# A change to a kernel

A Trainium2 kernel in raw Bass. Each change is traced through the code before it is run; then its result is given, and at the end why.

## The inputs

From the reference program:

~~~python
D_MODEL = 2048
BATCH = 1
SEQ = 256
DEPTH = 2
D_FOURIER = D_MODEL // 2
FOURIER_GROUPS = 8
FOURIER_GROUP_DIM = D_FOURIER // FOURIER_GROUPS
V_HEAD_DIM = 128
D_ATTN = D_MODEL // 2
N_HEADS = D_ATTN // V_HEAD_DIM
QK_NOPE_DIM = 128
QK_ROPE_DIM = 64
QK_HEAD_DIM = QK_NOPE_DIM + QK_ROPE_DIM
Q_LORA_RANK = D_MODEL // 4
KV_LORA_RANK = D_MODEL // 8
D_MIX = D_FOURIER + D_ATTN
IN_SPLITS = (D_FOURIER, D_FOURIER, Q_LORA_RANK, KV_LORA_RANK, QK_ROPE_DIM, D_ATTN)
D_IN = sum(IN_SPLITS)
ROPE_THETA = 10000.0
Q_BLOCK = 128
NORM_EPS = 1e-6
DEEPNORM_ALPHA = (2 * DEPTH) ** 0.25
DEEPNORM_BETA = (8 * DEPTH) ** -0.25
EPS = 1e-6
POOL_WINDOWS = (2, 4, 8, 16)
POOL_GROUPS = len(POOL_WINDOWS)
POOL_WIDTH = D_MODEL // 2
POOL_GC = POOL_WIDTH // POOL_GROUPS
DSA_HEADS = 16
DSA_HEAD_DIM = 64
DSA_WIDTH = DSA_HEADS * DSA_HEAD_DIM
IDX_HEADS = 16
IDX_DIM = 64
DSA_MAX_TOPK = 256
SWA_Q_HEADS = 32
SWA_KV_HEADS = 4
SWA_HEAD_DIM = 64
SWA_WIDTH = SWA_Q_HEADS * SWA_HEAD_DIM
def setup_inputs(seed=0):
    out = dict(first_inputs(seed))
    for name, value in second_inputs(seed + 1).items():
        if name != "x":
            out[name + "_2"] = value
    return out
def setup_inputs(seed=0):
    import zlib
    import numpy as np
    out = dict(_drawn_inputs(seed))
    spreads = {}
    factors = {'b_ada': 4.751,
     'q_norm': 8.0,
     'w_q_b': 3.031,
     'kv_norm': 8.0,
     'even_norm_2': 3.85,
     'even_pool_scale_2': 8.0,
     'even_q_gain_2': 8.0,
     'even_k_gain_2': 8.0,
     'odd_norm_2': 8.0,
     'odd_q_gain_2': 8.0,
     'odd_k_gain_2': 8.0,
     'odd_sinks_2': 34.63}
    for name, (base, spread) in spreads.items():
        noise = np.random.default_rng([zlib.crc32(name.encode()), seed]).standard_normal(out[name].shape)
        drawn = base * np.exp(spread * noise) if base else spread * noise
        out[name] = jnp.asarray(drawn.astype(out[name].dtype))
    for name, factor in factors.items():
        out[name] = (out[name] * factor).astype(out[name].dtype)
    return out
~~~

## The kernel

This version passes the check below. Parts that the changes do not touch are left out, as marked.

~~~python
import math
from collections import Counter
from contextlib import ExitStack
import numpy as np
import concourse.bass as bass
from concourse import mybir
F32 = mybir.dt.float32
F32R = mybir.dt.float32r
I32 = mybir.dt.int32
ALU = mybir.AluOpType
ACT = mybir.ActivationFunctionType
AX = mybir.AxisListType
D = 2048
S = 256
KT = D // 128
# ... lines 16 to 21 left out
NSTG = 9
# ... lines 23 to 26 left out
SLACK = 4
# ... lines 28 to 38 left out
        self.free = [(b, ()) for b in bufs]
# ... lines 40 to 43 left out
class Plan:
# ... lines 45 to 48 left out
        self.jobs = []
# ... lines 50 to 70 left out
        self.mod = {}
# ... lines 72 to 80 left out
    def step(self, kind, **s):
        self.order.append((kind, s))
        return s
# ... lines 84 to 119 left out
    def prep(self, job):
        slot, free = self.stgs.get()
        while not self.starting and slot >= NSTG:
            self.retired.extend(free)
            slot, free = self.stgs.get()
# ... lines 125 to 136 left out
    def run(self):
        n = len(self.jobs)
        held, weights = [], 0
# ... lines 140 to 149 left out
        for i in range(n + AHEAD):
# ... lines 151 to 170 left out
            while weights > AHEAD or self.starting and len(held) > AHEAD:
                j = held.pop(0)
                done(j)
                if j["mode"] in ("split", "raw"):
                    weights -= 1
    def group(self, cols, units, post, pre=None, late=None, early=None, final=False):
        g = {}
        n = sum(c[2] for c in cols)
        for q in range(8):
            src, at = [], 0
            for (w, c0, m) in cols:
                src.append((at, m, w, 2 * q, c0))
                at += m
            def body(job, q=q):
# ... lines 185 to 190 left out
                self.step("mm", q=q, mm0=g.get("mm0"), early=early if here else None, pair=g["pair"], free=g["free"] if q == 0 else (), split=job["split"],
                          hi=job["hi"], slot=job["slot"], units=units, h=[self.y_early[q]] * 2 if here else [self.h[2 * q], self.h[2 * q + 1]],
                          h_hi=[self.h_hi[2 * q], self.h_hi[2 * q + 1]] if job.get("fresh") else None)
                self.his.put(job["hi"], tok)
                self.stgs.put(job["slot"], tok)
# ... lines 196 to 203 left out
            self.jobs.append(dict(mode="split", src=src, n=n, mm=body, pre=pre if q == 0 else late if q == 3 else None,
                                  post=done if q == 7 else None, final=final and q == 7))
    def direct(self, split, nk, src, units, base, post, Tk, pre=None):
        g = {}
        nq = nk // 2
        for q in range(nq):
            def body(job, q=q):
# ... lines 211 to 214 left out
                self.step("direct", q=q, nk=nk, pair=g["pair"], free=free, ld=job["ld"], split=job.get("split"), lat=Tk["lat"],
                          hi=job.get("hi"), slot=job["slot"], units=units, base=base)
                if split:
                    self.his.put(job["hi"], tok)
                self.stgs.put(job["slot"], tok)
# ... lines 220 to 223 left out
            self.jobs.append(dict(mode="split" if split else "raw", src=src(q), n=sum(x[1] for x in src(q)), mm=body, pre=pre if q == 0 else None,
                                  post=done if q == nq - 1 else None))
    def ada(self, l, c0, n):
        st, out = {}, []
        per = 1024 // n
        for q in range(KT // per):
            def body(job, q=q):
                free = ()
                if q == 0:
                    st["a"], free = self.accs.get()
                    st["t"] = [None, None]
                prev = list(st["t"])
                for i in range(per):
                    st["t"][i] = self.tick("ada")
                self.step("ada", slot=job["slot"], per=per, n=n, q=q, a=st["a"], free=free, prev=prev, ld=job["ld"])
                self.stgs.put(job["slot"], st["t"][per - 1])
            def fin():
                f = c0 // 128
                acc = st["t"][per - 1]
                mm = None
                if c0 < 2 * D:
                    b, fr = self.now(self.banks)
                    mm = self.tick("ada_mm")
# ... lines 247 to 254 stand in the diff
                        b, fr = self.now(self.banks)
                        mm, u = self.tick("ada_mm"), self.tick("gate_row")
                        gg = c0 // 512 + g - 8
                        self.step("ada_row", bank=b, free=fr, n=n, per=per, a=st["a"], acc=acc, mm=mm, g=g, gg=gg,
                                  r=48 * l + f + 4 * g, gate_free=self.gate_free[gg])
                        self.gate[gg] = u
                        self.banks.put(b, u)
                self.accs.put(st["a"], mm)
            src = (0, n, f"w_ada{l}", per * q, c0)
            out.append(dict(mode="ada", src=[src], n=n, dve=body, post=fin if q == KT // per - 1 else None))
# ... lines 265 to 271 stand in the diff
                        st["shift"] = job
                        if q == 0:
                            st["bank"], st["free"] = self.now(self.banks)
                        return
                    other = st["shift"]
                    mm = self.tick("adap_mm")
                    self.step("adap", q=q, bank=st["bank"], free=st["free"] if q == 0 else (),
                              slots=[other["slot"], job["slot"]], ld=[other["ld"], job["ld"]])
# ... lines 280 to 299 stand in the diff
            toks = self.xn[q // 2]
            b, fr = self.now(self.banks)
            mm = self.tick("tr_mm")
# ... lines 303 to 309 stand in the diff
            self.h[2 * q] = self.h[2 * q + 1] = c
            self.tmps.put(i, c)
    def ln(self, x, post=None):
        s = dict(mv=self.small(4), v=self.small(2), y=self.small(2), nb=self.small(1), t=self.small(2), nbt=self.tick("nb"))
        self.step("ln", x=x, post=post, **s)
        self.norm = dict(how="ln", ready=s["nbt"], y=s["y"], mv=s["mv"], nb=s["nb"], nm=post["nm"] if post else None)
    def rms(self, sst, ss, nss):
        y, yt = self.small(2), self.tick("rms_y")
        self.step("rms", sst=sst, ss=ss, nss=nss, v=self.small(2), y=y, t=self.small(2), yt=yt)
        self.norm = dict(how="rms", ready=yt, y=y)
# ... lines 320 to 323 left out
    def mod_h(self, l, qs):
        self.transposed("mod", l, qs)
        self.mod_free = self.h[2 * qs[-1]]
    def post_norm(self, l):
        tk = [self.tick("post_norm") for _ in range(4)]
        s = dict(l=l, ln=self.ln_in, x=self.x[1, 3], mv=self.small(4), v=self.small(2), y=self.small(2), t=self.small(2),
# ... lines 330 to 333 left out
        else:
            s["ss"] = self.small(4)
            for _ in range(4):
# ... lines 337 to 340 left out
    def gate_post(self, l, blocks):
        def post(pair, mm):
            if blocks[-1] == KT - 1:
# ... lines 344 to 351 left out
        def gate(pair, mm):
            free = []
            for j in range(2):
# ... lines 355 to 359 left out
                free.append(pr)
# ... lines 361 to 373 left out
    def y_rest(self):
        self.drain()
        self.pbuf.free = [f for f in self.pbuf.free if f[0] != 3]
# ... lines 377 to 379 left out
        for k in range(KT):
            self.z[k] = None
    def out_post(self, l, g):
        def post(pair, mm, mm0=None):
            free = []
            for t in range(2):
# ... lines 386 to 388 left out
                if l < 2:
                    i, ifree = self.now(self.tmps)
                    x, st = self.tick("out_x"), self.tick("out_stat")
# ... lines 392 to 418 left out
    def mla(self, l):
# ... lines 420 to 444 left out
        def rope(dst, x, name):
            yield
            yield
            b, fr = yield from self.take(self.banks)
# ... lines 449 to 457 left out
        def latents():
            yield
            yield
            b, fr = yield from self.take(self.banks)
# ... lines 462 to 494 left out
        def fourier(g):
            b, fr = yield from self.take(self.banks)
# ... lines 497 to 505 left out
            b, fr = yield from self.take(self.banks)
# ... lines 507 to 516 left out
            b, fr = yield from self.take(self.banks)
# ... lines 518 to 558 left out
        def heads(h):
# ... lines 560 to 566 left out
            P, D, ex = [None, None], [None, None], [None, None]
# ... lines 568 to 578 left out
            for n in range(2):
                D[n] = self.tick("prob")
                self.step("prob", buf=P[n], ss=ss[n], ri=self.small(2), ex=ex[n])
            for _ in range(SLACK):
                yield
            for n in range(2):
                b, fr = yield from self.take(self.banks)
                mm = self.tick("pt_mm")
                self.step("pt_mm", bank=b, free=fr, buf=P[n], d=D[n])
# ... lines 588 to 595 left out
                b, fr = yield from self.take(self.banks)
                mm = self.tick("av_mm")
                self.step("av_mm", h=h + n, bank=b, free=fr, buf=i, c=c, v=Tk["v", h // 2])
# ... lines 599 to 609 left out
    def softmax_heads(self, kind, h, Tk, qtok, ktok, ttok, rq, mask, zb):
# ... lines 611 to 613 left out
        mm = self.tick("sm_mm")
        self.step("sm_mm", layer=kind, h=h, banks=[b0, b1], free=[f0, f1], q=qtok, k=ktok)
        yield
        L, nm, nmx, ss, es, ex, d = ([None, None] for _ in range(7))
# ... lines 618 to 625 left out
        for n in range(2):
            es[n] = self.small(2) if kind == "odd" else None
            ex[n] = self.tick("sm_exp")
            self.step("sm_exp", layer=kind, h=h + n, buf=L[n], nm=nm[n], ss=ss[n], es=es[n], nmx=nmx[n])
        yield
# ... lines 631 to 637 stand in the diff
        for n in range(2):
            b, fr = yield from self.take(self.banks)
            mm = self.tick("smt_mm")
            self.step("smt_mm", bank=b, free=fr, buf=L[n], d=d[n])
            self.rbuf.put(L[n], mm)
# ... lines 643 to 648 left out
        b, fr = yield from self.take(self.banks)
        mm = self.tick("sv_mm")
        self.step("sv_mm", layer=kind, h=h, bank=b, free=fr, bufs=pt, c=c, v=Tk["v"])
# ... lines 652 to 658 left out
    def head_rinv(self, nb, qbase, qtoks, v, out):
        b, fr = yield from self.take(self.banks)
        mm = None
        for k in range(nb):
            while not self.sqbuf.free or ("q", k) not in qtoks:
                yield
            i, ifree = self.sqbuf.get()
            a = self.tick("qsq")
# ... lines 667 to 672 stand in the diff
            yield
        n = 4 * nb
        a = self.tick("rinv_in")
        self.step("rinv_in", bank=b, n=n, v=v, mm=mm)
        self.banks.put(b, a)
# ... lines 678 to 684 left out
    def k_norm(self, parts, sq, raw, gq, gk, Tk, second=False):
        for n, (so, ko, wo) in enumerate(parts):
            yield
            yield
            b, fr = yield from self.take(self.banks)
            mm = self.tick("kn_sum")
            self.step("kn_sum", bank=b, free=fr, so=so, sq=sq[n])
# ... lines 692 to 714 left out
    def even(self):
        w, l = "even_w_in", 2
        Tk, arf = {}, []
        def begin():
            arf.extend(self.ar)
# ... lines 720 to 723 left out
        def iq_post(j):
            def post(pair, mm):
                for m in range(2):
                    Tk["iq", 2 * j + m] = self.tick("iq_out")
                self.step("iq_out", pair=pair, mm=mm, dst=IQ + 4 * j * S, free=tuple(arf), sig="iq_out")
# ... lines 729 to 738 left out
        def value_iw(vi):
            yield
            yield
            b, fr = yield from self.take(self.banks)
            mm = self.tick("vi_mm")
            self.step("vi_mm", bank=b, free=fr, vi=vi)
# ... lines 745 to 805 left out
        def pooling(g):
            b, fr = yield from self.take(self.banks)
# ... lines 808 to 814 left out
            b, fr = yield from self.take(self.banks)
# ... lines 816 to 832 left out
    def odd(self):
        w, l = "odd_w_in", 3
        Tk, arf, tm = {}, [], {}
        qr = [{} for _ in range(4)]
        def begin():
            arf.extend(self.ar)
# ... lines 839 to 841 left out
        def kv_post(pair, mm):
            r = [self.tick("k3_out") for _ in range(2)]
            s = [self.tick("k3_sq") for _ in range(2)]
# ... lines 845 to 850 left out
        def q_post(j):
            def post(pair, mm):
# ... lines 853 to 855 left out
                self.step("iq_out", pair=pair, mm=mm, dst=IQ + 4 * j * S, free=tuple(arf), sig="q3_out")
# ... lines 857 to 860 left out
        def heads(j):
            while ("k", 1) not in Tk:
                yield
            for h in range(8 * j, 8 * j + 8, 2):
                self.start(self.softmax_heads("odd", h, Tk, Tk["q", h // 2], Tk["k", h // 16], [tm[h], tm[h + 1]], qr[j], None,
# ... lines 866 to 871 left out
    def interleave(self, n0, extra, n1, some):
        body = self.jobs[n0:]
        del self.jobs[n0:]
        out, e = [], 0
        for i, j in enumerate(body):
            due = some * (i + 1) / n1 if i < n1 else some + (len(extra) - some) * (i + 1 - n1) / (len(body) - n1)
            while e < len(extra) and e < due:
                out.append(extra[e])
                e += 1
            out.append(j)
        out += extra[e:]
        self.jobs.extend(out)
    def lead(self, first, trans, layer):
        n = len(self.jobs)
        begin = layer()
        def lead():
            first()
# ... lines 889 to 891 left out
        def more(q):
# ... lines 893 to 895 left out
            if q == 5:
                self.zw = self.h[KT - 1]
        self.jobs[n]["first"] = lead
        for q in range(8):
            self.jobs[n + q]["fresh"] = True
        for q in range(1, 6):
            self.jobs[n + q]["pre"] = lambda q=q: more(q)
        return n
    def whole(self):
        self.banks.get()
        self.banks.put(0, ("ca", 1))
        begin0 = self.mla(0)
        first, rest = self.jobs[0:24], self.jobs[24:]
# ... lines 909 to 934 stand in the diff
            self.banks.put(b, self.tick("bias"))
        def setup():
            b1, f1 = self.banks.get()
            self.banks.put(b1, self.tick("vec"))
            b2, f2 = self.banks.get()
            self.banks.put(b2, self.tick("buckets", 2))
            b3, f3 = self.banks.get()
# ... lines 942 to 949 stand in the diff
        ex = []
        for c0 in (2 * D, 2 * D + 1024):
            ex += self.ada(0, c0, 1024)
        for c0 in (0, 1024, D, D + 1024):
            ex += self.ada(1, c0, 1024)
# ... lines 955 to 958 left out
        n1 = self.lead(norm1, lambda qs: self.mod_h(1, qs), lambda: self.mla(1))
        self.w_out(1, "w_out1")
        ex = []
        for c0 in (2 * D, 2 * D + 1024):
            ex += self.ada(1, c0, 1024)
# ... lines 964 to 973 left out
        self.lead(norm3, lambda qs: self.transposed("on", None, qs), self.odd)
# ... lines 975 to 978 left out
def unit(kind, bk, off, c0, n=128, t=0):
    return dict(kind=kind, bk=bk, off=off, c0=c0, n=n, t=t)
# ... lines 981 to 998 left out
SEM = {}
def build(nc, A):
    with ExitStack() as ctx:
        def sb(name, shape, dt=F32):
            return ctx.enter_context(nc.sbuf_tensor(name, shape, dt))
# ... lines 1004 to 1011 left out
        with ExitStack() as same:
            stg = [same.enter_context(nc.sbuf_tensor(f"stg{i}", [128, 2, 512], F32)) for i in range(NSTG)]
            AR = same.enter_context(nc.sbuf_tensor("AR", [128, 14080], F32))
# ... lines 1015 to 1017 left out
        X = sb("X", [128, 2, D])
        Hh = sb("Hh", [128, KT, S], F32R)
        Hl = sb("Hl", [128, KT, S], F32R)
        with ExitStack() as same:
            Z = same.enter_context(nc.sbuf_tensor("Z", [128, KT, S], F32))
        ZL = sb("ZL", [128, KT, S], F32R)
        GT = sb("GT", [128, D])
        AC = sb("AC", [128, D])
        TMP = [sb(f"TMP{i}", [128, 512]) for i in range(2)]
        for whole, tiles in ((AR, stg), (ARL, wlo)):
            tiles += [whole[:, 3072 + i * 1024:4096 + i * 1024].rearrange("p (k n) -> p k n", k=2) for i in range(EXTRA)]
        RX = sb("RX", [128, 768])
        CZ = RX[:, 0:512].rearrange("p (k n) -> p k n", k=16)
# ... lines 1031 to 1043 left out
        BCL = sb("BCL", [128, 96])
        CA = sb("CA", [128, 16])
        MOD = sb("MOD", [128, 32])
# ... lines 1047 to 1056 left out
        scr = nc.dram_tensor("r_scratch", [64, 384], F32, kind="Internal").ap()
        cst = A["consts"]
        XN = Z[:, :, :].rearrange("p k s -> p (k s)").rearrange("p (t n) -> p t n", t=2)
        weights = {f"w_ada{l}": A["w_ada"][l] for l in range(2)}
        for l in range(2):
            for n in ("w_in", "w_q_b", "w_kv_b", "w_out"):
                weights[f"{n}{l}"] = A[n][l]
        for n in ("even_w_in", "even_w_out", "odd_w_in", "odd_w_out"):
            weights[n] = A[f"{n}_2"][0]
# ... lines 1066 to 1078 left out
        def acc_of(s, i):
            return AC[:, s["a"] * 1024 + i * s["n"]:s["a"] * 1024 + (i + 1) * s["n"]]
        def staged(s, i):
            t = stg[s["slot"]]
# ... lines 1083 to 1104 left out
        def sync(e):
            q = Queue(e)
            e.dma_start(ROWS[0:16, :], A["c"].rearrange("a (k p) -> (a k) p", p=128)).then_inc(SEM["c_landed"], 16)
            e.dma_start(IDN[:, :], cst[:, 0:128]).then_inc(SEM["c_landed"], 16)
            for t in range(2):
                e.dma_start(X[:, t, :], A["x"][0, t * 128:(t + 1) * 128, :]).then_inc(SEM["x_landed"], 16)
            for kind, s in plan.order:
                if kind == "load":
# ... lines 1113 to 1119 stand in the diff
                            dst = stg[slot][:, :, :].rearrange("p k n -> p (k n)")
                            src = weights[w][k * 128:(k + 1) * 128, c0:c0 + n]
                        e.dma_start(dst, src).then_inc(SEM[f"landed{slot}"], 16)
                elif kind == "out" and s["l"] == 3 and s["g"] == 3:
                    t = s["t"]
# ... lines 1125 to 1129 left out
        def gpsimd(e):
            q = Queue(e)
            e.dma_start(BRW[:, :], A["b_ada"].rearrange("l (b p) -> (l b) p", p=128)).then_inc(SEM["brw_landed"], 16)
            for dst, src in (
# ... lines 1134 to 1137 left out
                e.dma_start(dst, src).then_inc(SEM["const_landed"], 16)
            for place, n, src in (("qn", 8, A["q_norm"]), ("kvn", 4, A["kv_norm"]), ("ps", 8, A["even_pool_scale_2"]),
                                  ("en", 16, A["even_norm_2"]), ("on", 16, A["odd_norm_2"])):
                at = PLACE[place]
                e.dma_start(ROWS[at:at + n, :], src.rearrange("l (b p) -> (l b) p", p=128)).then_inc(SEM["rows_landed"], 16)
            for name in ("even_q_gain_2", "even_k_gain_2", "odd_q_gain_2", "odd_k_gain_2"):
                at = PLACE[name]
                for h in range(2):
                    src = cst[0:1, 4608:4672] if name.startswith("even") and h == 0 else A[name]
                    e.dma_start(ROWS[at:at + 1, 64 * h:64 * h + 64], src).then_inc(SEM["rows_landed"], 16)
# ... lines 1148 to 1150 left out
            def toeplitz(dst, h0, n):
                src = bass.AP(scr.tensor, h0 * 384, [[1, 128], [384, n], [1, 256]])
                e.dma_start(dst.rearrange("p (h j) -> p h j", h=n), src).then_inc(SEM["toep_landed"], 16)
            for kind, s in plan.order:
                if kind == "setup":
# ... lines 1156 to 1163 left out
                elif kind == "ln_load":
                    q.wait_ge(s["scores"])
                    for o, v in ((0, A["ln_g"]), (D, A["ln_b"])):
                        src = bass.AP(v.tensor, s["l"] * D, [[0, 128], [1, D]])
                        e.dma_start(ar(o, D), src).then_inc(SEM["ln_landed"], 16)
# ... lines 1169 to 1187 left out
        def tensor(e):
# ... lines 1189 to 1191 left out
            def mm(out, l, r, start, stop):
                return e.matmul(out, l, r, start=start, stop=stop, skip_group_check=True)
            for kind, s in plan.order:
                if "bank" in s and kind != "setup":
                    B = PB[s["bank"]]
                if kind == "mm":
# ... lines 1198 to 1201 left out
                    for kk in range(2) if s["h_hi"] else ():
# ... lines 1203 to 1205 left out
                        for u in s["units"]:
                            b = PM[2 * s["pair"] + u["bk"]]
                            first = k == 0 and u["bk"] not in opened
# ... lines 1209 to 1241 left out
                    for kk in () if s["h_hi"] or s["mm0"] else range(2):
# ... lines 1243 to 1245 left out
                        for u in s["units"]:
                            b = PM[2 * s["pair"] + u["bk"]]
                            first = k == 0 and u["bk"] not in opened
                            opened.add(u["bk"])
                            wh, wl = (W[:, kk, u["c0"]:u["c0"] + u["n"]] for W in (H, L))
                            if u["kind"] == "A":
                                out = b[0:u["n"], u["off"]:u["off"] + S]
                                mm(out, wh, xh[:, kk, :], first, False)
                                mm(out, wh, xl[:, kk, :], False, False)
                                ins = mm(out, wl, xh[:, kk, :], False, k == KT - 1)
                            else:
                                out = b[:, u["off"]:u["off"] + u["n"]]
                                tk = slice(u["t"] * 128, u["t"] * 128 + 128)
                                mm(out, xh[:, kk, tk], wh, first, False)
                                mm(out, xh[:, kk, tk], wl, False, False)
                                ins = mm(out, xl[:, kk, tk], wh, False, k == KT - 1)
                    ins.then_inc(SEM["mm"], 1)
                elif kind == "direct" and s["split"] is None:
# ... lines 1264 to 1266 left out
                    W = stg[s["slot"]]
                    ins = None
                    for kk in range(2):
                        k = 2 * s["q"] + kk
                        opened = set()
                        for u in s["units"]:
                            b = PM[2 * s["pair"] + u["bk"]]
                            first = k == 0 and u["bk"] not in opened
                            opened.add(u["bk"])
                            x = ar(LAT + (s["base"] + k) * S, S)
                            a = W[:, kk, u["c0"]:u["c0"] + 128]
                            if u["kind"] == "A":
                                ins = mm(b[:, u["off"]:u["off"] + S], a, x, first, k == s["nk"] - 1)
                            else:
                                a = bass.AP(a.tensor, a.offset, [list(a.ap[0]), [256, 2], [1, 128]])
                                ins = mm(b[:, u["off"]:u["off"] + 256], x[:, u["t"] * 128:u["t"] * 128 + 128], a,
                                         first, k == s["nk"] - 1)
                    ins.then_inc(SEM["mm"], 1)
                elif kind == "direct":
# ... lines 1286 to 1288 left out
                    H, L = whi[s["hi"]], wlo[s["slot"]]
                    ins = None
                    for kk in range(2):
                        k = 2 * s["q"] + kk
                        opened = set()
                        for u in s["units"]:
                            b = PM[2 * s["pair"] + u["bk"]]
                            first = k == 0 and u["bk"] not in opened
# ... lines 1297 to 1299 left out
                            wh, wl = (W[:, kk, u["c0"]:u["c0"] + 128] for W in (H, L))
                            out = b[:, u["off"]:u["off"] + 256]
                            last = k == s["nk"] - 1
                            if u["kind"] == "A":
                                mm(out, wh, xh, first, False)
                                mm(out, wh, xl, False, False)
                                ins = mm(out, wl, xh, False, last)
                            else:
                                wh, wl = (bass.AP(a.tensor, a.offset, [list(a.ap[0]), [256, 2], [1, 128]]) for a in (wh, wl))
                                xh, xl = (x[:, u["t"] * 128:u["t"] * 128 + 128] for x in (xh, xl))
                                mm(out, xh, wh, first, False)
                                mm(out, xh, wl, False, False)
                                ins = mm(out, xl, wh, False, last)
                    ins.then_inc(SEM["mm"], 1)
                elif kind == "adap":
                    q.wait_all(s["free"])
# ... lines 1316 to 1333 stand in the diff
                    q.wait_all(s["free"])
                    q.wait_ge(s["acc"])
                    q.wait_ge(const)
                    nb, per = s["n"] // 128, s["per"]
                    for j in range(nb):
                        for m in range(per):
                            ins = mm(B[:, j:j + 1], acc_of(s, m)[:, j * 128:(j + 1) * 128], ONE[:, 0:1],
                                     j == 0 and m == 0, m == per - 1)
                    ins.then_inc(SEM["ada_mm"], 1)
                elif kind == "ada_row":
# ... lines 1344 to 1347 left out
                    for m in range(s["per"]):
                        mm(B[:, :], ONE[:, :], acc_of(s, m)[:, g * 512:(g + 1) * 512], m == 0, False)
# ... lines 1350 to 1359 left out
                elif kind == "setup":
# ... lines 1361 to 1371 left out
                elif kind == "trans":
                    q.wait_all(s["free"])
                    q.wait_ge(c_in)
                    for kk in range(2):
                        for t in range(2):
                            k = 2 * s["q"] + kk
                            q.wait_ge(s["src"][t])
# ... lines 1379 to 1381 left out
                elif kind == "rope_mm":
# ... lines 1383 to 1385 left out
                    e.matmul(B[:, 0:S], ROT[:, :], ar(s["dst"], S), start=True, stop=True).then_inc(SEM["rope_mm"], 1)
                elif kind == "lat_sum":
# ... lines 1388 to 1390 left out
                    for (first, nb, col) in ((0, 4, 0), (4, 2, 2)):
                        for t in range(2):
                            for k in range(nb):
                                q.wait_ge(s["sq"][first + k])
                                ins = mm(B[:, col + t:col + t + 1], ar(SQ + (first + k) * S + t * 128, 128), ONE[:, 0:1],
                                         n == 0, k == nb - 1)
# ... lines 1397 to 1408 left out
                elif kind == "fc_mm":
                    q.wait_ge(s["fs"])
                    q.wait_all(s["free"])
                    T = pbuf(s["buf"])
# ... lines 1413 to 1439 left out
                elif kind == "pt_mm":
                    q.wait_ge(s["d"])
                    q.wait_all(s["free"])
                    P = pbuf(s["buf"])
# ... lines 1444 to 1493 left out
                elif kind == "qsum":
# ... lines 1495 to 1497 left out
                    k, nb = s["k"], s["nb"]
                    for t in range(2):
                        o = t * 2 * nb + 2 * k
                        ins = mm(B[:, o:o + 2], ar(SQ2 + s["buf"] * 512 + t * 128, 128), BLK, k == 0 and t == 0, k == nb - 1 and t == 1)
# ... lines 1502 to 1545 left out
        def scalar(e):
# ... lines 1547 to 1549 left out
            def act(out, x, f=ACT.Copy, **k):
                return e.activation(out, x, f, **k)
            for kind, s in plan.order:
                if "bank" in s and kind != "setup":
                    B = PB[s["bank"]]
                if "pair" in s:
                    P0, P1 = PM[2 * s["pair"]], PM[2 * s["pair"] + 1]
                if kind == "split":
                    q.wait_ge(s["ld"])
                    q.wait_all(s["hfree"])
                    n = s["n"]
                    act(whi[s["hi"]][:, :, 0:n], stg[s["slot"]][:, :, 0:n]).then_inc(SEM["hi"], 1)
# ... lines 1562 to 1568 stand in the diff
                    gg = s["gg"]
                    act(GT[:, gg * 512:(gg + 1) * 512], B[:, :]).then_inc(SEM["gate_row"], 1)
                elif kind == "setup":
                    for n, T in enumerate((SIN, COS)):
                        q.wait_ge(("rope_arg", 2 + n))
                        act(T[:, :], T[:, :], ACT.Sin).then_inc(SEM["rope_tab"], 1)
                elif kind == "trans":
                    if s["q"] % 2:
                        q.wait_ge(s["mm"])
                        q.wait_all(s["tfree"])
                        q.wait_all(s["need"])
                        for kk in range(2):
                            k = 2 * s["q"] + kk
                            out, pin = TMP[s["tmp"]][:, kk * S:(kk + 1) * S], B[:, kk * S:(kk + 1) * S]
                            if s["how"] == "mod":
                                ins = act(out, pin, ACT.Identity, bias=MOD[:, k:k + 1], scale=MOD[:, 16 + k:17 + k])
                            else:
                                q.wait_ge(vec)
                                o = PLACE[s["how"]] + k
                                ins = act(out, pin, scale=VEC[:, o:o + 1])
                        ins.then_inc(SEM["tr_odd"], 1)
                    if s["q"] == 0:
                        q.wait_ge(s["mm"])
                        q.wait_all(s["need"])
                        q.wait_ge(s["h_free"])
                        for k in range(2):
                            pin = B[:, k * S:(k + 1) * S]
                            if s["how"] == "mod":
                                ins = act(Hh[:, k, :], pin, ACT.Identity, bias=MOD[:, k:k + 1], scale=MOD[:, 16 + k:17 + k])
                            else:
                                q.wait_ge(vec)
                                o = PLACE[s["how"]] + k
# ... lines 1601 to 1606 left out
                elif kind == "xn":
# ... lines 1608 to 1610 left out
                    if s["how"] == "ln":
                        ins = act(XN[:, 1, cols], X[:, 1, cols], ACT.Identity, bias=sm(s["nb"], 1), scale=sm(s["y"] + 1, 1))
# ... lines 1613 to 1615 left out
                elif kind == "post_norm" and s["l"] == 0:
# ... lines 1617 to 1620 left out
                    act(sm(s["nm"], 1), sm(s["sum"], 1), scale=-1.0 / D).then_inc(SEM["pn_mean"], 1)
# ... lines 1622 to 1718 left out
                elif kind == "qsq":
                    q.wait_ge(s["q"])
                    q.wait_all(s["bfree"])
                    act(ar(SQ2 + s["buf"] * 512, S), ar(s["src"], S), ACT.Square).then_inc(SEM["qsq"], 1)
                elif kind == "iq_out":
                    q.wait_ge(s["mm"])
                    q.wait_all(s["free"])
                    for m in range(2):
                        act(ar(s["dst"] + 2 * m * S, 512), (P0, P1)[m][:, :]).then_inc(SEM[s["sig"]], 1)
# ... lines 1728 to 1737 left out
                elif kind == "p_out":
                    q.wait_ge(s["mm"])
                    q.wait_all(s["free"])
                    dst = AC[:, s["j"] * 1024:(s["j"] + 1) * 1024].rearrange("p (g t n) -> p g t n", g=2, t=2)
# ... lines 1742 to 1760 left out
        def vector(e):
            q = Queue(e)
            own = [0]
            def seen(ins):
                own[0] += 1
                ins.then_inc(SEM["ve"], 1)
                return ("ve", own[0])
# ... lines 1768 to 1804 left out
            z = seen(e.memset(CZ[:, :, :], 0.0))
# ... lines 1806 to 1811 left out
            e.tensor_copy(CZ[:, :, 0], CA[:, :]).then_inc(SEM["cz"], 1)
            def setup(s):
# ... lines 1814 to 1819 left out
                e.tensor_copy(AR[0:32, 896:1280], b2[0:32, 0:384]).then_inc(SEM["buckets"], 1)
                e.tensor_tensor(AR[0:32, 2560:2944], AR[0:32, 2560:2944], b2[0:32, 0:384], ALU.add).then_inc(SEM["buckets"], 1)
# ... lines 1822 to 1827 left out
                for n, (dst, shift) in enumerate(((SIN, 0.0), (COS, 0.25))):
# ... lines 1829 to 1838 left out
                    a = seen(e.tensor_scalar(dst[:, :], ar(2304, S), 2 * math.pi * shift, 3.1415925, ALU.add, ALU.min))
                    q.wait_ge(a)
                    e.tensor_scalar(dst[:, :], dst[:, :], -3.1415925, None, ALU.max).then_inc(SEM["rope_arg"], 1)
# ... lines 1842 to 1849 left out
            for kind, s in plan.order:
                if "bank" in s and kind != "setup":
# ... lines 1852 to 1854 left out
                if kind == "split":
# ... lines 1856 to 1858 left out
                    e.tensor_tensor(wlo[s["slot"]][:, :, 0:n], stg[s["slot"]][:, :, 0:n], whi[s["hi"]][:, :, 0:n].bitcast(F32),
                                    ALU.subtract).then_inc(SEM["lo"], 1)
                elif kind == "ada":
# ... lines 1862 to 1864 left out
                    for i in range(s["per"]):
                        k = s["per"] * s["q"] + i
                        if s["q"] == 0:
                            ins = e.tensor_scalar(acc_of(s, i), staged(s, i), CA[:, k:k + 1], None, ALU.mult)
                        else:
                            q.wait_ge(s["prev"][i])
                            ins = stt(acc_of(s, i), staged(s, i), CA[:, k:k + 1], acc_of(s, i), ALU.mult, ALU.add)
                        ins.then_inc(SEM["ada"], 1)
                elif kind == "adap_col":
# ... lines 1874 to 1882 stand in the diff
                    nb, f, o = s["n"] // 128, s["f"], s["o"]
                    dst = MOD[:, f:f + nb]
                    q.wait_ge(s["mm"])
                    q.wait_ge(("bias", 1))
                    q.wait_ge(s["mod_free"])
                    ins = e.tensor_tensor(dst, B[:, 0:nb], BCL[:, o:o + nb], ALU.add)
                    if s["add"]:
                        q.wait_ge(seen(ins))
                        ins = e.tensor_scalar(dst, dst, 1.0, None, ALU.add)
                    ins.then_inc(SEM["mod"], 1)
                elif kind == "bias":
                    q.wait_ge(("bias_mm", 1))
                    e.tensor_copy(BCL[:, :], B[:, 0:96]).then_inc(SEM["bias"], 1)
                elif kind == "setup":
                    setup(s)
                elif kind == "trans":
                    T = TMP[s["tmp"]]
                    if s["q"] % 2 == 0:
# ... lines 1901 to 1904 left out
                        q.wait_all(s["need"])
                        for kk in range(2):
                            k = 2 * s["q"] + kk
                            out, pin = T[:, kk * S:(kk + 1) * S], B[:, kk * S:(kk + 1) * S]
                            if s["how"] == "mod":
                                ins = e.tensor_scalar(out, pin, MOD[:, 16 + k:17 + k], MOD[:, k:k + 1], ALU.mult, ALU.add)
                            else:
                                q.wait_ge(vec)
                                o = PLACE[s["how"]] + k
# ... lines 1914 to 1920 left out
                elif kind == "ln":
# ... lines 1922 to 1926 left out
                    if s["post"]:
# ... lines 1928 to 1931 left out
                        seen(e.tensor_scalar(v[:, 0:1], sm(p["sq"], 1), 1.0 / D, EPS, ALU.mult, ALU.add))
# ... lines 1933 to 1938 left out
                    stt(sm(s["nb"], 1), mv[:, 2:3], -1.0, y[:, 1:2], ALU.mult, ALU.mult).then_inc(SEM["nb"], 1)
                elif kind == "rms":
# ... lines 1941 to 1945 left out
                    a = seen(e.tensor_scalar(v, v, 1.0 / D, EPS, ALU.mult, ALU.add))
                    rsqrt2(v, y, sm(s["t"], 2), a, "rms_y")
                elif kind == "xn":
# ... lines 1949 to 1952 left out
                    if s["how"] == "rms":
# ... lines 1954 to 1959 left out
                elif kind == "post_norm":
# ... lines 1961 to 1963 left out
                    for t in range(2):
# ... lines 1965 to 1967 left out
                        for o in (0, 1024):
                            x = X[:, t, o:o + 1024]
                            stt(x, x, y[:, t:t + 1], ar(D + o, 1024), ALU.mult, ALU.add).then_inc(SEM["post_norm"], 1)
# ... lines 1971 to 1984 left out
                elif kind == "out":
# ... lines 1986 to 1988 left out
                    if s["l"] < 2:
                        T = TMP[s["tmp"]]
# ... lines 1991 to 2005 left out
                elif kind == "rope":
                    T, dst = TMP[s["tmp"]], ar(s["dst"], S)
# ... lines 2008 to 2014 left out
                    e.tensor_tensor(dst, dst, T[:, 0:S], ALU.add).then_inc(SEM["rope"], 1)
# ... lines 2016 to 2068 left out
                elif kind == "prob":
                    P = pbuf(s["buf"])
# ... lines 2071 to 2205 left out
        def _(e):
            sync(e)
        @block.gpsimd
        def _(e):
            gpsimd(e)
        @block.scalar
        def _(e):
            scalar(e)
        @block.vector
        def _(e):
            vector(e)
        @block.tensor
        def _(e):
# ... lines 2219 to 2279 left out
~~~

## The check

Each version is built for the chip and then run in the instruction-level simulator with its race detector on. The run must end, and the outputs must be finite and agree with the reference within bounds. A version can fail by a data race, a semaphore race, a deadlock, NaN or inf, wrong values, a read of memory that it has not written, or a refusal by the build. The simulator fills memory that was never written with NaN and refuses most reads of bytes that still belong to an earlier tile.

## Change 1, to the kernel above

~~~diff
--- before.py
+++ after.py
@@ -247,8 +247,8 @@
                     u = self.tick("mod")
                     self.step("ada_col", bank=b, free=fr, n=n, per=per, a=st["a"], acc=acc, mm=mm, f=f, o=48 * l + f,
                               add=c0 >= D, mod_free=self.mod_free)
-                    for g in range(n // 512):
-                        self.mod[l, c0 // 512 + g] = u
+                    for g in range(n // 256):
+                        self.mod[l, c0 // D, c0 % D // 256 + g] = u
                     self.banks.put(b, u)
                 else:
                     for g in range(n // 512):
@@ -265,7 +265,7 @@
         return out
     def ada_pe(self, g):
         st, out = {}, []
-        for q in range(KT // 2):
+        for q in range(KT // 4):
             for half in range(2):
                 def body(job, q=q, half=half):
                     if half == 0:
@@ -280,20 +280,21 @@
                     self.stgs.put(other["slot"], mm)
                     self.stgs.put(job["slot"], mm)
                     st["mm"] = mm
-                    if q == KT // 2 - 1:
+                    if q == KT // 4 - 1:
                         st["a"], afree = self.accs.get()
                         st["ev"] = self.tick("adap_out")
                         self.step("adap_out", bank=st["bank"], mm=mm, a=st["a"], free=afree)
                         self.banks.put(st["bank"], st["ev"])
-                src = (0, 512, "w_ada0", 2 * q, half * D + g * 512)
-                out.append(dict(mode="pe", src=[src], n=512, mm=body))
+                src = (0, 256, "w_ada0", 4 * q, half * D + g * 256)
+                out.append(dict(mode="pe", src=[src], n=256, mm=body))
         def columns():
             b, fr = self.now(self.banks)
             mm, u = self.tick("ada_mm"), self.tick("mod")
-            self.step("adap_col", bank=b, free=fr, a=st["a"], ev=st["ev"], mm=mm, f=4 * g)
+            self.step("adap_col", bank=b, free=fr, a=st["a"], ev=st["ev"], mm=mm, f=2 * g)
             self.banks.put(b, u)
             self.accs.put(st["a"], mm)
-            self.mod[0, g] = self.mod[0, 4 + g] = u
+            for half in range(2):
+                self.mod[0, half, g] = u
         return out, columns
     def transposed(self, how, l, qs):
         for q in qs:
@@ -303,7 +304,7 @@
             i, ifree = self.now(self.tmps)
             a, hh, c = self.tick("tr_even" if q % 2 == 0 else "tr_odd"), self.tick("h_hi"), self.tick("h_lo")
             self.h_hi[2 * q] = self.h_hi[2 * q + 1] = hh
-            need = [t for k in (2 * q, 2 * q + 1) for t in (self.mod[l, 4 + k // 4], self.mod[l, k // 4])] if how == "mod" else []
+            need = [t for t in (self.mod[l, 1, q], self.mod[l, 0, q])] if how == "mod" else []
             self.step("trans", q=q, how=how, bank=b, free=fr, src=toks, mm=mm, tmp=i, tfree=ifree, need=need, aff=a,
                       hh=hh, h_free=self.h_free)
             self.banks.put(b, a)
@@ -631,7 +632,7 @@
         for n in range(2):
             d[n] = self.tick("sm_prob")
             self.step("sm_prob", layer=kind, buf=L[n], ss=ss[n], es=es[n], ri=self.small(2), ex=ex[n])
-        for _ in range(SLACK):
+        for _ in range(SLACK + (2 if kind == "odd" and h % 8 == 0 else 0)):
             yield
         pt, c = [None, None], [None, None]
         bufs, = yield from self.take_two(self.pt2buf)
@@ -667,6 +668,9 @@
             self.step("qsq", buf=i, bfree=ifree, src=qbase + k * S, q=qtoks["q", k])
             yield
             yield
+            if nb == 4 and k == 0:
+                yield
+                yield
             mm = self.tick("qsum")
             self.step("qsum", bank=b, free=fr, k=k, nb=nb, buf=i, a=a)
             self.sqbuf.put(i, mm)
@@ -909,26 +913,26 @@
         del self.jobs[:]
         self.ln(("x_landed", 32))
         self.normed(range(4))
-        ada = [self.ada_pe(q) for q in range(4)]
+        ada = [self.ada_pe(q) for q in range(8)]
         self.jobs.extend(ada[0][0])
         def enter(q):
             ada[q][1]()
-            self.mod_h(0, (2 * q, 2 * q + 1))
-            if q == 3:
+            self.mod_h(0, (q,))
+            if q == 7:
                 self.zw = self.h[KT - 1]
         def enter0():
             enter(0)
             begin0()
         first[0]["pre"] = enter0
-        for q in range(4):
-            held = [first[8 * g + 2 * q + i] for g in range(3) for i in range(2)]
-            more = ada[q + 1][0] if q < 3 else []
+        for q in range(8):
+            held = [first[8 * g + q] for g in range(3)]
+            more = ada[q + 1][0] if q < 7 else []
             for i, j in enumerate(held):
-                self.jobs.extend(more[min(4 * i + 2 * (i > 1), 16):min(4 * i + 4 + 2 * (i > 0), 16)])
+                self.jobs.extend(more[4 * i:4 * i + 4])
                 self.jobs.append(j)
-                if i == 4 and q < 3:
+                if i == 2 and q < 7:
                     j["pre"] = lambda q=q: enter(q + 1)
-                j["last_chunk"] = q == 3
+                j["last_chunk"] = q == 7
         def setup_bias():
             b, fr = self.banks.get()
             self.step("bias", bank=b, free=fr)
@@ -942,8 +946,8 @@
             self.banks.put(b3, self.tick("angle"))
             self.step("setup", bank=[b1, b2, b3], free=[f1, f2, f3])
             self.ar = (("scr_landed", 32), ("rope_tab", 2))
-        self.jobs[6]["pre"] = setup_bias
-        self.jobs[14]["pre"] = setup
+        self.jobs[4]["pre"] = setup_bias
+        first[8]["pre"] = setup
         n0 = len(self.jobs)
         self.jobs.extend(rest)
         self.w_out(0, "w_out0")
@@ -1113,7 +1117,10 @@
                     slot = s["slot"]
                     q.wait_all(s["free"])
                     for (at, n, w, k, c0) in s["src"]:
-                        if n <= 512:
+                        if w == "w_ada0" and n == 256:
+                            dst = stg[slot][:, :, :].rearrange("p k n -> p (k n)").rearrange("p (k n) -> p k n", k=4)
+                            src = weights[w][k * 128:(k + 4) * 128, c0:c0 + n].rearrange("(k p) n -> p k n", p=128)
+                        elif n <= 512:
                             dst = stg[slot][:, :, at:at + n]
                             src = weights[w][k * 128:(k + 2) * 128, c0:c0 + n].rearrange("(k p) n -> p k n", p=128)
                         else:
@@ -1316,18 +1323,19 @@
                     q.wait_ge(("cz", 1))
                     for half in range(2):
                         q.wait_ge(s["ld"][half])
-                    for i in range(2):
-                        k = 2 * s["q"] + i
+                    for i in range(4):
+                        k = 4 * s["q"] + i
                         for half in range(2):
-                            o = 64 * half + 32 * i
-                            ins = mm(B[o:o + 32, :], CZ[:, k, :], stg[s["slots"][half]][:, i, :], s["q"] == 0, s["q"] == KT // 2 - 1)
+                            o = 64 * half + 32 * (i % 2)
+                            w = stg[s["slots"][half]][:, i // 2, 256 * (i % 2):256 * (i % 2) + 256]
+                            ins = mm(B[o:o + 32, 0:256], CZ[:, k, :], w, k < 2, k >= KT - 2)
                     ins.then_inc(SEM["adap_mm"], 1)
                 elif kind == "adap_col":
                     q.wait_all(s["free"])
                     q.wait_ge(s["ev"])
                     q.wait_ge(const)
-                    x = acc_of(dict(a=s["a"], n=512), 0)
-                    for j in range(4):
+                    x = acc_of(dict(a=s["a"], n=256), 0)
+                    for j in range(2):
                         ins = mm(B[:, 2 * j:2 * j + 2], x[:, j * 128:(j + 1) * 128], BLK, j == 0, True)
                     ins.then_inc(SEM["ada_mm"], 1)
                 elif kind == "ada_col":
@@ -1562,7 +1570,7 @@
                 elif kind == "adap_out":
                     q.wait_ge(s["mm"])
                     q.wait_all(s["free"])
-                    act(acc_of(dict(a=s["a"], n=512), 0), B[:, :]).then_inc(SEM["adap_out"], 1)
+                    act(acc_of(dict(a=s["a"], n=256), 0), B[:, 0:256]).then_inc(SEM["adap_out"], 1)
                 elif kind == "ada_row":
                     q.wait_ge(s["mm"])
                     q.wait_ge(s["gate_free"])
@@ -1874,9 +1882,9 @@
                     f = s["f"]
                     q.wait_ge(s["mm"])
                     q.wait_ge(("bias", 1))
-                    e.tensor_tensor(MOD[:, f:f + 4], B[:, 0:8:2], BCL[:, f:f + 4], ALU.add)
-                    dst = MOD[:, 16 + f:20 + f]
-                    a = seen(e.tensor_tensor(dst, B[:, 1:8:2], BCL[:, 16 + f:20 + f], ALU.add))
+                    e.tensor_tensor(MOD[:, f:f + 2], B[:, 0:4:2], BCL[:, f:f + 2], ALU.add)
+                    dst = MOD[:, 16 + f:18 + f]
+                    a = seen(e.tensor_tensor(dst, B[:, 1:4:2], BCL[:, 16 + f:18 + f], ALU.add))
                     q.wait_ge(a)
                     e.tensor_scalar(dst, dst, 1.0, None, ALU.add).then_inc(SEM["mod"], 1)
                 elif kind == "ada_col":
~~~

### Trace

1. Hunks in order.
- `ada`: `self.mod` keys become (l, half, 256-column group).
- `ada_pe`: 4 trips by 2 halves of 256 columns, row block `4 * q`; `f=2 * g`.
- `transposed`: `need` reads the new keys.
- `softmax_heads`, `head_rinv`: extra yields.
- `whole`: eight `ada_pe` groups, new interleave, `enter` on `i == 2`, `last_chunk` at q 7, `setup_bias` on job 4, `setup` on `first[8]`.
- `sync`: four-row-block load.
- `tensor`: `adap` over four k, `adap_col` over two j.
- `scalar`: `adap_out` on 256 columns.
- `vector`: two MOD columns per half.

2. Do keys written match keys read? `adap` group g writes (0,0,g) and (0,1,g) for g 0..7. `ada(1, c0, 1024)` has n // 256 = 4: c0=0 gives (1,0,0..3), 1024 gives (1,0,4..7), D gives (1,1,0..3), 3072 gives (1,1,4..7). `transposed` reads (l,1,q), (l,0,q) for q 0..7; q owns k = 2q, 2q+1, hence columns 256q..256q+255. All match.

3. Load layout. The slot is [128, 2, 512] flattened to 1024 floats and cut as k=4, n=256, so row block i sits at 256i. The matmul reads `[:, i // 2, 256 * (i % 2):...]`: i=0 at 0, 1 at 256, 2 at 512, 3 at 768. Same bytes. Source rows for q=3 are 12*128..16*128 = 2048, in range. Columns reach 2048+7*256+256 = 4096, the end of the scale half. The branch test needs n == 256; the other `w_ada0` jobs have n = 1024. One DMA, +16, as before.

4. PSUM accumulation. `CZ[:, k, :]` is 128 by 32, so each output is one quadrant. Half 0: k=0 to partitions 0..31, k=1 to 32..63; half 1 uses 64 and 96. `k < 2` starts each of the four quadrants once. The Trainium skill's PSUM page says `first_mm` clears bank by quadrant, so starts in separate quadrants do not harm each other. k=2..15 accumulate, with even k in the first quadrant and odd k in the second; stop at 14 and 15 is each quadrant's last. Columns 0..255 on all 128 partitions are written, exactly what `adap_out` reads.

5. Evacuation and columns. `acc_of(dict(a, n=256), 0)` is `AC[:, 1024a:1024a+256]` for both writer and reader. j=0 starts the bank and writes columns 0:2; j=1 writes 2:4 where the bits are clear and overwrites. VectorE reads 0:4:2 and 1:4:2, two columns each, against BCL f and 16+f, f = 0,2..14. MOD 16+f..18+f ends at 32. The `mod` increment is on the final add, after `q.wait_ge(a)`. VectorE is a strict FIFO and the preceding shift add is ahead of the op carrying `a`, as its structure was. Operands are legal: one PSUM input and an fp32 SBUF output.

6. Does `enter` see a finished group? The list is ada[0] (8 jobs, 0..7), ada[1][0:4] (8..11), `first[0]` (12), ada[1][4:8] (13..16), `first[8]` (17), `first[16]` (18) with enter(1). The last adap job is followed by one held job, then the entering job. Before, the sixteen jobs were dealt 4,6,4,2, followed by held 3, then held 4 with `enter`: also one job between. The start has four pe jobs between ada[0] and `first[0]` both times. `st["a"]` and `st["ev"]` thus exist under the same spacing. q=6 carries enter(7), and q=7 has no more; `self.zw` is then set.

7. Is an h needed too early? `first[8 * g + q]` uses h[2q], h[2q+1], and the next triple q+1 follows enter(q+1). Triples cover q 0..7 for g 0..2, all 24 jobs once, each group in ascending q. Start at q=0 and stop at q=7 stay right.

8. Overwritten `pre` entries. `first[16..22]` receive enter, where formerly only 16, 18, 20 did. `first[19]` is q == 3, where `group` may place `late`. `first[8]` is q == 0 of group 1, where `group` may place `pre`. The arguments in `mla` are left out; nothing printed shows either in use there.

9. Order of `setup` against `begin0`. Formerly setup stood on job 14 and `first[0]` on job 20, so `self.ar = (("scr_landed", 32), ("rope_tab", 2))` was assigned before `enter0` ran `begin0()`. Now `first[0]` is job 12 and `first[8]` job 17: `begin0()` runs first. Does begin snapshot the value? `even` and `odd` print `arf.extend(self.ar)` inside `begin`, a copy at that moment, and consumers use `free=tuple(arf)`. `mla` returns the same kind of callable, but its body is left out.

10. What the snapshot would lose. Setup writes `AR[0:32, 896:1280]`, `AR[0:32, 2560:2944]` and ar(2304, S), and a GpSimd transfer counted by `scr_landed` appears to read AR into scratch. Later layer-0 writes into AR at the q=7 posts would carry no wait on `scr_landed`. PE, ScalarE and VectorE are chained through `hi`, `lo` and `mm`, but the ordering an author has for a DMA is its completion semaphore, as the Trainium skill's DMA page says, so that chain does not cover the DMA's read. The same tuple holds `rope_tab`, which orders the Sin tables; whether `rope` waits separately is left out.

11. Banks for setup. At job 17 the adap bank of ada[1] is either held or just put. If two are free, b1 and b3 coincide and b2 differs; f3 is then the `vec` token, put before the third get. Each get after the first is preceded by a put, and the adap group holds at most one bank, so no starvation is visible. `setup_bias` at job 4 falls inside ada[0], as job 6 did.

12. Added yields. `k == 0` and `h % 8 == 0` shift only plan order; buffers `i` and `L[n]` remain held until their put, so tokens stay correct. A stall would need an unseen limit.

13. Weighing. The layout, accumulation, keys and interleave all close. The open place is step 9: `self.ar` is assigned after `begin0`, and the sibling layers copy it in `begin`. If `mla` does likewise, layer 0 loses its order against the scratch DMA over AR, a data race found before values matter. The deciding lines are hidden, so the forecast leans to the race without certainty.

Verdict before the run: it fails with a data race (chance of passing: 44 in 100).

### Result

The version failed with a data race.

~~~text
RaceCondition: Single-core race (core 0)
WRITE(AR) without proper synchronization with prior op READ(AR) that updates scr_landed to 16, but this WRITE only waited on scr_landed >= 0. The prior op is SDMA packets on SWDGE queue 0 (qPoolDynamic) engines 0,1,2,3,4,5,6,7,8,9,10,11,12,13,14,15 (#28 on engine 0).
Prior Instruction I-1391 :  PL DMACopy wait:S[buckets]>=1 out=[dt.float32@r_scratch_set:[[384, 32], [1, 384]]] in=[dt.float32@AR_set+896:[[14080, 32], [1, 384]]] queue=qPoolDynamic mode=Copy oob_is_err=True cce_op=AluOpType.bypass single_packet=False ant_dge_precooked=False  update:S[scr_landed]+=16
Current Instruction I-1664 : ACT Activation out=[dt.float32@AR_set+768:[[14080, 128], [1, 256]]] in=[dt.float32@PM0_set+256:[[512, 128], [1, 256]], 0, 1, 0] func=ActivationFunctionType.Copy  update:S[q_out]++1
~~~

## Trying a fix

Steps 9 and 10 found this fault: I-1391, the `scr_landed` copy from AR+896, is unfinished when I-1664 (`q_out`) writes AR+768..1023, waiting only for `scr_landed` >= 0. `setup` must precede `begin0()` on `first[0]`; job 6, the last trip of `ada[0]`, matches the old job 14.

~~~diff
--- before.py
+++ after.py
@@ -948,5 +948,5 @@
             self.ar = (("scr_landed", 32), ("rope_tab", 2))
         self.jobs[4]["pre"] = setup_bias
-        first[8]["pre"] = setup
+        self.jobs[6]["pre"] = setup
         n0 = len(self.jobs)
         self.jobs.extend(rest)
~~~

Job 6 precedes `first[0]` at job 12, so `begin0()` finds `self.ar` with `scr_landed` 32 and `rope_tab` 2, as before the change. Banks are drawn with the bias bank and the first adap bank returned, as at the old job 14. Any `pre` of `first[8]` is kept again. The risk is in left-out scheduling and in the new `enter` on `first[19]`, which could replace a `late` hook; a second fault may have been hidden. Chance of passing: 80 in 100.

The patched version passed the check.

The run confirms that `setup` on job 6 orders the AR writes behind the scratch copy; the patched version was not run on a chip. "is unfinished when" overstates the message, which reports missing order. That `begin0()` copies `self.ar` was a guess at `mla`'s left-out body. This cures the fault but gives up the later place on `first[8]`; jobs 7 to 11 also precede `first[0]`, untested.

## Why change 1 failed

A tuple of tokens copied while the plan is built orders only what it held at the copy. Before the change, `setup` assigned `self.ar` six jobs ahead of `begin0()`. The Trainium skill's DMA page gives the other half of the rule: the completion semaphore is the ordering an author has. A chip is exposed too, since a late DMA could put `q_out` values into the scratch table; how likely that is was not run.

The trace in hindsight. Steps 9 and 10 decided it. One item in step 10 goes beyond the print: it lists `ar(2304, S)` among setup's writes, but the printed line only reads it, and a write would be in left-out lines. Nothing in the verdict rests on it. Recounted and right: jobs 12, 17 and 18 for `first[0]`, `first[8]` and `first[16]`, the old deal 4,6,4,2, and the AR regions 896:1280 and 2560:2944.

Step 9 inferred the unseen body of `mla` from `even` and `odd`; the two runs bear that out. Step 10 guessed that the counted transfer reads AR, and the message confirms it. Steps 8, 11 and 12 also leaned on left-out lines. The patched version keeps the interleave, the layout, the yields and the `enter` hook on `first[19]`, so under the simulator those gave no fault. It moves `setup` off job 17, so its pass does not test step 11's account of the banks there, nor the replaced `pre` of `first[8]` in step 8.

To carry over. When a change moves hooks that run while the plan is built, list each job's index before and after, and check that every copied token tuple is assigned before the hook that copies it.
